# A change to a kernel

A Trainium2 kernel in raw Bass. Each change is traced through the code before it is run; then its result is given, and at the end why.

## The inputs

From the reference program:

~~~python
D_MODEL = 2048
BATCH = 1
SEQ = 256
DEPTH = 1
DEC_BATCH = 8
DEC_SEQ = 4
PAST_LEN = 2048
PAGE_SIZE = 128
N_BRANCH = 3
BRANCH_W = 3 * D_MODEL // 8
DK_A = 128
DV_A = 128
H_A = BRANCH_W // DV_A
CONV_W = 4
CHUNK_A = 64
DK_B = 64
DV_B = 128
H_B = BRANCH_W // DV_B
GLA_RANK = 16
GLA_NORMALIZER = 16.0
CHUNK_B = 16
N_C = 64
H_C = BRANCH_W // N_C
DECAY_LORA = 64
AAA_LORA = 64
GATE_LORA = 128
GN_EPS = 64e-5
D_FF = 5504
NORM_EPS = 1e-6
QKV_A = 2 * H_A * DK_A + H_A * DV_A
A_COLS = (QKV_A, H_A * DV_A, H_A, H_A)
B_COLS = (H_B * DK_B, H_B * DK_B, H_B * DV_B, H_B * DV_B, GLA_RANK)
C_COLS = (BRANCH_W, BRANCH_W, BRANCH_W, DECAY_LORA, AAA_LORA, GATE_LORA)
N_A = sum(A_COLS)
N_B = sum(B_COLS)
N_CC = sum(C_COLS)
N_GATE = N_BRANCH * D_MODEL
IN_COLS = (N_A, N_B, N_CC, N_GATE)
N_IN = sum(IN_COLS)
kernel_name = 'hybrid_gdn_gla_rwkv7_macaron_step'
~~~

The reference program's inputs, by name, type and shape:

~~~text
x_prompt: float32 [1, 256, 2048]
x_sample: float32 [8, 4, 2048]
state_gdn: float32 [1, 8, 6, 128, 128]
state_gdn_conv: float32 [1, 8, 3, 2304]
state_gla: float32 [1, 8, 6, 64, 128]
state_rwkv: float32 [1, 8, 12, 64, 64]
state_rwkv_shift: float32 [1, 8, 1, 2560]
w_in: float32 [1, 2048, 14108]
conv_a: float32 [1, 4, 2304]
a_log: float32 [1, 6]
dt_bias: float32 [1, 6]
gdn_norm: float32 [1, 128]
gla_gk_up: float32 [1, 16, 384]
gla_gk_bias: float32 [1, 384]
gla_norm: float32 [1, 128]
rwkv_mu: float32 [1, 2560]
rwkv_w0: float32 [1, 768]
rwkv_w_up: float32 [1, 64, 768]
rwkv_a0: float32 [1, 768]
rwkv_a_up: float32 [1, 64, 768]
rwkv_g_up: float32 [1, 128, 768]
rwkv_k_k: float32 [1, 768]
rwkv_k_a: float32 [1, 768]
rwkv_r_k: float32 [1, 768]
rwkv_ln_w: float32 [1, 768]
rwkv_ln_b: float32 [1, 768]
w_branch: float32 [1, 3, 768, 2048]
w_out: float32 [1, 2048, 2048]
norm_ff1: float32 [1, 2048]
w_ff1_up: float32 [1, 2048, 11008]
w_ff1_down: float32 [1, 5504, 2048]
norm_mix: float32 [1, 2048]
norm_ff2: float32 [1, 2048]
w_ff2_up: float32 [1, 2048, 11008]
w_ff2_down: float32 [1, 5504, 2048]
norm_final: float32 [2048]
~~~

## The kernel

This version passes the check below. Parts that the changes do not touch are left out, as marked.

~~~python
import math
from contextlib import ExitStack
import concourse.bass as bass
from concourse import mybir
F32 = mybir.dt.float32
F32R = mybir.dt.float32r
ALU = mybir.AluOpType
ACT = mybir.ActivationFunctionType
ADD, SUB, MUL = ALU.add, ALU.subtract, ALU.mult
P = 128
D = 2048
KD = D // P
TP, NSEQ, TS = 256, 8, 4
# ... lines 14 to 18 left out
BT = BW // P
# ... lines 20 to 26 left out
BLOCKS = ((0, 128, CP), (128, 128, CP), (256, 32, CS))
# ... lines 28 to 57 left out
    use, group = [0] * RING, 2
# ... lines 59 to 62 left out
        use = [u + p["times"] * c for u, c in zip(use, p["per"])]
# ... lines 64 to 73 left out
def build(nc, i, o):
    ctx = ExitStack()
    with ctx:
# ... lines 77 to 109 left out
        seqmask = fixed("seqmask", [32, NSEQ])
# ... lines 111 to 122 left out
        ybuf = ymap("ybuf", [P, 3 * BT, NT])
        YB, YA, YC = 0, BT, 2 * BT
# ... lines 125 to 142 left out
        ps = ctx.enter_context(nc.psum_tensor("ps", [P, 8, 512], F32))
# ... lines 144 to 304 left out
            def weave(units):
                for j, k in woven_units("pe", units):
                    name, it, s = WOVEN_SLOTS[j]
                    p, q, r = PLAN[name], s % RING, s % 4
                    if k == 0 and r == 0:
                        pe.wait_ge(acc_empty, p["group0"] + it * p["groups"] + s // 4)
                    if k == 0:
                        pe.wait_ge(lo_ready[q], use(p, s, it) + 2)
                    for c in range(2):
                        mm = three(ps[:, 6 + c, 0:NT], q, (2 * k + c) * P, xh[:, 4 * r + k, :],
                                   xl[:, 4 * r + k, :], r == 0 and k == 0, r == 3 and k == 3)
                    if k == 3:
                        mm.then_inc(multiplied[q], 1)
# ... lines 318 to 368 left out
        def act_program(act):
            def split(place):
# ... lines 371 to 373 left out
                act.activation(hi[:, q, :], raw[:, q, :], ACT.Copy).then_inc(hi_ready[q], 1)
            def phase(name):
                p = PLAN[name]
                size = {"up": 4, "do": p["n"], "br": 2}.get(name[0:2], 4)
                def body(it):
                    for s in range(p["n"]):
# ... lines 380 to 386 left out
                        if name.startswith("up"):
# ... lines 388 to 395 left out
                            act.activation(hidh[:, bass.ds(m, 1), :], prodt[:, 1:2, :],
                                           ACT.Copy).then_inc(hid_hi, 1)
# ... lines 398 to 401 left out
                        if name == "branch" and g % 3 == 2:
                            act.wait_ge(sem("gated"), it * 4 + 2 * (g // 3 + 1))
                            pair = bass.ds((it * 2 + g // 3) * 2, 2)
                            act.activation(xh[:, pair, :], merged[:, pair, :], ACT.Copy).then_inc(sem("merged_hi"), 1)
                turns(act, p, body, name == LAST)
            def weave(units):
                for j, k in woven_units("act", units):
                    name, it, s = WOVEN_SLOTS[j]
                    p, q = PLAN[name], s % RING
                    if k == 0:
                        split(ahead(p, s, it))
                    if k < 3 or s % 4 < 3:
                        continue
                    g = it * p["groups"] + s // 4
                    G = p["group0"] + g
                    n = G - PLAN["inA"]["group0"]
                    act.wait_ge(multiplied[q], use(p, s, it) + 2)
                    if n:
                        act.wait_ge(sem("kept_stored"), 16 * n)
                    else:
                        act.wait_ge(sem("consts"), 2)
                    if name == "inA":
                        act.activation(kept[:, :, GAP:SEQW], ps[:, 6:8, 0:TP], ACT.Copy)
                        act.activation(kept[:, :, SEQW:PW].rearrange("p c (b t) -> p c b t", t=GAP + TS)[:, :, :, GAP:],
                                       ps[:, 6:8, TP:NT].rearrange("p c (b t) -> p c b t", t=TS),
                                       ACT.Copy).then_inc(acc_empty, 1)
                        dst, src = projA[:, 2 * g:2 * g + 2, :], kept[:, :, :]
                    else:
                        act.activation(kept[:, :, 0:NT], ps[:, 6:8, 0:NT], ACT.Copy).then_inc(acc_empty, 1)
                        m = n - GROUPS_A
                        dst = (projB[:, 2 * m:2 * m + 2, :] if name != "gate" else
                               gatesD[:, g // 8, g % 8 * 2 * NT:(g % 8 * 2 + 2) * NT].rearrange("p (c t) -> p c t", c=2))
                        src = kept[:, :, 0:NT]
                    act.wait_ge(acc_empty, G + 1)
                    act.dma_start(dst, src).then_inc(sem("kept_stored"), 16)
# ... lines 437 to 453 left out
        def act_split(act, src, dst, n, done):
            for k in range(n):
                act.activation(dst[:, k, :], src[:, k, :], ACT.Copy).then_inc(done, 1)
        def act_setup(act):
            pass
        def act_norm(act, n):
# ... lines 460 to 464 left out
            def high(k):
                act.wait_ge(sem("normed_ready"), n * KD + k + 1)
                act.activation(xh[:, k, :], normed[:, k % 2, :], ACT.Copy).then_inc(sem("xn_hi"), 1)
# ... lines 468 to 574 left out
            def weave(units):
                for j, k in woven_units("dve", units):
                    name, it, s = WOVEN_SLOTS[j]
                    if k == 3:
                        split(ahead(PLAN[name], s, it))
# ... lines 580 to 654 left out
            def link(self, ins):
                self.n += 1
                ins.then_inc(sem(self.name), 1)
                self.eng.wait_ge(sem(self.name), self.n)
            def mark(self, ins, step):
                self.done[step] = self.done.get(step, 0) + 1
                ins.then_inc(sem(step), 1)
                if self.name != "pe_chain":
                    self.eng.wait_ge(sem(step), self.done[step])
            def need(self, step, by=1):
                self.needed[step] = self.needed.get(step, 0) + by
                self.eng.wait_ge(sem(step), self.needed[step])
# ... lines 667 to 673 left out
        proj = Map(arena0, y_c)("proj", [P, 24, PW])
        NEG = -math.exp(-0.5)
        def kind(b):
            t0, n, c = BLOCKS[b]
# ... lines 678 to 690 left out
        def maps_C(n, tag):
# ... lines 692 to 701 left out
            for k in ("kl", "bl", "rr", "aa"):
                t[k] = m(k + tag, [P, 3, n])
            for k in ("klT", "blT", "aT", "vT"):
# ... lines 705 to 707 left out
            for k in ("w", "zb", "nv", "z"):
                t[k] = (f if n == P else m)(k + tag, [P, 3, P])
            t["pl"] = m("pl" + tag, [P, 3, 8])
# ... lines 711 to 714 left out
            else:
                t["sd"] = m("sdC", [P, NSEQ, P])
                t["s0"] = m("s0C", [P, NSEQ, P])
# ... lines 718 to 723 stand in the diff
        wloraC = preC("wloraC", [P, BW])
        gupC = Map(y_c - BW * 4 - 64, y_c)("gupC", [P, BW])
# ... lines 726 to 737 left out
        def region(r, n, m, rows=None):
            rows = slice(0, n) if rows is None else rows
            return psf[rows, r * 1024:(r + 1) * 1024].rearrange("p (h t) -> p h t", t=P)[:, 0:6, 0:m]
# ... lines 741 to 744 left out
        def bc(ap, axis, size):
            ap = ap.unsqueeze(axis)
            shape = list(ap.shape)
            shape[axis] = size
            return ap.to_broadcast(shape)
# ... lines 750 to 837 left out
        U = dict(feat=6, hist=16, shift=60, rec=6, bfeat=4, lora=6, kk=8, prod=8, tok=2,
                 wz=2, z=1, scz=0, sco=2, s0t=1, ssz=1, sso=3, s8t=1, fin=4,
                 conv=4, head=8, gc=4, aprod=6, az=4, ascz=2, asco=3, assz=0, asso=2,
                 bgk=12, fin2=15, hn=12, afin=8, bfin=10, bprod=3, bsco=1, bsso=4)
# ... lines 842 to 883 left out
        def pe_mixC(pe, weave):
# ... lines 885 to 912 left out
            for b in range(3):
                m, n, c, nch, t0, _ = kind(b)
                t = tC[b // 2]
                for g in range(2):
                    p0 = 3 * g
# ... lines 918 to 954 left out
                    if n == P:
                        for j in range(nch):
# ... lines 957 to 962 left out
                            for p in range(3):
# ... lines 964 to 969 left out
                                pe.matmul(ps[:, 4, p * P:(p + 1) * P], t["blT"][u, p, :], t["z"][u, p, :], start=True, stop=False)
                                mm = pe.matmul(ps[:, 4, p * P:(p + 1) * P], t["klT"][u, p, :], t["vT"][u, p, :], start=False, stop=True)
# ... lines 972 to 980 left out
                    else:
                        for p in range(3):
                            e.eng.wait_ge(sem("C_sd"), 32 * (p0 + p + 1))
                            for k in range(NSEQ):
                                mm = pe.transpose(ps[:, k // 4, k % 4 * P:k % 4 * P + P], t["sd"][:, k, :], ident[:, :])
                            e.mark(mm, "C_s0t")
# ... lines 987 to 996 stand in the diff
                            e.need("ss_z_kept")
                            for par in range(2):
                                q, h = 3 * par + p, slice(64 * par, 64 * par + 64)
                                pe.matmul(ps[h, 5, 0:32], t["z"][0:32, p, h], t["qb"][0:32, q, :], start=True, stop=False, skip_group_check=True)
                                pe.matmul(ps[h, 5, 0:32], t["vT"][0:32, p, h], t["qk"][0:32, q, :], start=False, stop=True, skip_group_check=True)
# ... lines 1002 to 1009 stand in the diff
                            for k in range(NSEQ):
                                mm = pe.transpose(ps[:, k // 4, k % 4 * P:k % 4 * P + P], t["s0"][:, k, :], ident[:, :])
                            e.mark(mm, "C_s8t")
                            weave(U["s8t"])
# ... lines 1014 to 1016 left out
            for p in range(BT):
                mm = pe.matmul(ps[:, p, 0:NT], ones64[:, :], ybuf[:, YC + p, :], start=True, stop=True)
# ... lines 1019 to 1032 left out
            for p in range(BT):
                mm = pe.matmul(ps[:, p, 0:NT], gupC[:, p * P:(p + 1) * P], proj[:, 19, 0:NT], start=True, stop=True)
            e.mark(mm, "hn_sum")
# ... lines 1036 to 1041 stand in the diff
            rep = lambda k: v[:, :, :, k:k + 1].to_broadcast([P, tiles, nch, c])
            return v[:, :, :, 1:], v[:, :, :, 0:c], rep(c // 2), rep(c), v[:, :, :, c]
        def act_mixC(act, weave):
            e = on(act, "act_chain")
            e.need("last_turned")
            e.mark(act.activation(srowC[0:9, :], psf[0:9, 512:512 + N_C], ACT.Copy), "shift_rows")
            for k in range(20):
                m = (18, 19)[k] if k < 2 else k - 2
                e.need("shifted")
                e.link(act.activation(proj[:, m, 0:TP], shB[:, k % 2, 0:TP], ACT.Copy))
                e.mark(act.activation(proj[:, m, TP:NT].rearrange("p (b t) -> p b t", t=TS),
                                      shB[:, k % 2, TP:TP + NSEQ * 7].rearrange("p (b t) -> p b t", t=7)[:, :, GAP:],
                                      ACT.Copy), "compact")
# ... lines 1055 to 1069 left out
            for b in range(3):
                m, n, c, nch, t0, _ = kind(b)
                t = tC[b // 2]
                for g in range(2):
# ... lines 1074 to 1079 left out
                    act.activation(chunks(t["rr"][:, :, :], c), inc, ACT.Exp)
                    act.activation(chunks(t["aa"][:, :, :], c), exc, ACT.Exp)
                    e.mark(act.activation(t["pl"][:, :, 0:nch], last, ACT.Exp), "C_exps")
                    weave(U["feat"] + U["prod"])
                    e.need("C_tok")
                    for k, dst in enumerate(("klT", "blT", "aT", "vT")):
                        cp = act.activation(t[dst][0:n, :, :], ps[0:n, 2 + k, 0:3 * P].rearrange("p (h t) -> p h t", t=P), ACT.Copy)
                    e.mark(cp, "C_tok_kept")
                    weave(U["tok"] + sum(SOLVE[n]) + U["wz"] + U["z"])
                    if n == P:
                        for j in range(nch):
                            weave(U["scz"])
                            e.need("sc_os")
                            e.mark(act.activation(ybuf[:, YC + 3 * g:YC + 3 * g + 3, t0 + CP * j:t0 + CP * j + CP],
                                                  ps[:, 2, 0:3 * CP].rearrange("p (h t) -> p h t", t=CP), ACT.Copy), "sc_o_kept")
                            weave(U["sco"])
                    else:
# ... lines 1097 to 1103 stand in the diff
            weave(U["fin2"] + 2 * U["fin"])
        def act_norm_tail(e, act, tag, sq_):
            e.need("fin_eps")
            e.link(act.activation(sq_[:, :, :], sq_[:, :, :], ACT.Ln))
            e.mark(act.activation(sq_[:, :, :], sq_[:, :, :], ACT.Exp, scale=-0.5), "fin_rs")
        def dve_mixC(dve, weave):
# ... lines 1110 to 1155 left out
            for b in range(3):
                m, n, c, nch, t0, _ = kind(b)
# ... lines 1158 to 1161 left out
                for g in range(2):
                    p0 = 3 * g
                    inc, exc, mid, end, _ = cums(csC, p0, b)
                    C = lambda k: chunks(t[k][:, :, :], c)
                    A = lambda k: t[k][:, :, :]
                    e.link(dve.tensor_tensor(C("dm"), inc, mid, SUB))
                    e.link(dve.tensor_tensor(C("ai"), exc, mid, SUB))
                    e.mark(dve.tensor_tensor(C("kl"), end, inc, SUB), "diff")
                    e.need("C_exps")
                    r_, k_ = proj[:, p0:p0 + 3, t0:t0 + n], proj[:, 6 + p0:9 + p0, t0:t0 + n]
                    kk_, bb_ = kkC[:, p0:p0 + 3, t0:t0 + n], bbC[:, p0:p0 + 3, t0:t0 + n]
                    e.link(dve.tensor_tensor(A("ri"), r_, A("ri"), MUL))
                    e.link(dve.tensor_tensor(A("bi"), bb_, A("ki"), MUL))
                    e.link(dve.tensor_tensor(A("ki"), k_, A("ki"), MUL))
                    e.mark(dve.scalar_tensor_tensor(A("ai"), kk_, -1.0, A("ai"), MUL, MUL), "feat")
# ... lines 1177 to 1183 stand in the diff
                    for par in range(2):
                        q = slice(3 * par, 3 * par + 3)
                        mb = lambda k: bc(m[k][:, :], 1, 3)
# ... lines 1187 to 1191 left out
                        if par:
                            e.mark(ins, "mats")
# ... lines 1194 to 1197 left out
                    for par in range(2):
                        e.link(dve.tensor_tensor(t["qk"][0:n, 3 * par:3 * par + 3, :], parity(0, par, n, n), mb("ui"), MUL))
# ... lines 1200 to 1206 stand in the diff
                    e.mark(dve.tensor_copy(t["zb"][0:n, :, :], ps[0:n, 4, 0:3 * P].rearrange("p (h t) -> p h t", t=P)), "C_z_kept")
                    weave(U["z"])
                    if n == P:
                        for j in range(nch):
                            u = slice(CP * j, CP * j + CP)
                            e.need("sc_z")
                            e.mark(dve.tensor_tensor(t["z"][u, :, :], ps[u, 0, 0:3 * P].rearrange("p (h t) -> p h t", t=P),
                                                     t["zb"][u, :, :], ADD), "sc_z_kept")
                            for par in range(2):
                                h = slice(64 * par, 64 * par + 64)
                                e.link(dve.tensor_tensor(t["sw"][h, :, h], t["s"][h, g, :, h],
                                                         t["pl"][h, :, j:j + 1].to_broadcast([64, 3, 64]), MUL))
                            weave(U["scz"])
                            e.need("sc_os")
                            for par in range(2):
                                h = slice(64 * par, 64 * par + 64)
# ... lines 1223 to 1229 left out
                        if b == 1:
# ... lines 1231 to 1233 left out
                            for par in range(2):
                                h = slice(64 * par, 64 * par + 64)
# ... lines 1236 to 1241 left out
                    else:
                        for p in range(3):
                            e.need("C_s0t")
# ... lines 1245 to 1260 stand in the diff
                            yy = ybuf[:, YC + p0 + p, t0:t0 + n]
                            e.link(dve.tensor_tensor(yy, ps[:, 5, 0:32], yy, ADD))
                            e.need("C_s8t")
                            if p0 + p:
                                dve.wait_ge(sem("C_so8_stored"), p0 + p)
                            for par in range(2):
                                h = slice(64 * par, 64 * par + 64)
# ... lines 1268 to 1272 left out
                            weave(U["s8t"])
# ... lines 1274 to 1276 left out
            Y = ybuf[:, YC:YC + 6, :]
# ... lines 1278 to 1307 left out
        sqA = preA("sqA", [P, BT, NT])
        def maps_A(n, tag):
            m = Map(startA, y_a)
            t = recur_tiles(m, n, tag, 6, ("dt",))
            al = Map(startA, y_a)
            for k in ("w", "zb", "z"):
                t[k] = (al if n == P else m)(k + tag, [P, 6, P])
            for k in ("gb", "dd"):
                t[k] = (al if n == P else m)(k + tag, [P, 6, P])
            t["eg"] = (al if n == P else m)("eg" + tag, [P, 6, n])
            for k in ("kb", "kd", "vb"):
# ... lines 1319 to 1323 left out
            t["pl"] = m("pl" + tag, [P, 6, 8])
# ... lines 1325 to 1327 left out
            else:
                for k in range(2):
# ... lines 1330 to 1335 stand in the diff
        sqG = finA("sqG", [P, BT, NT])
        zgG = finA("zgG", [P, BT, NT])
# ... lines 1338 to 1360 left out
        def sample_states(pool, e, stored, t, count, tag, src, dst):
            def load(h):
                pool.dma_start(t["s0", h % 2][:, :, :], src(h)).then_inc(sem(f"{tag}_s0_{h % 2}"), 16)
            load(0)
            load(1)
            for h in range(count):
                e.need("s_new")
                pool.dma_start(dst(h), t["s0", h % 2][:, :, :]).then_inc(sem("out_stored"), 16)
# ... lines 1369 to 1374 left out
        def pe_mixA(pe, weave):
# ... lines 1376 to 1395 left out
            for b in range(3):
                m, n, c, nch, t0, _ = kind(b)
# ... lines 1398 to 1408 left out
                for h in range(6):
                    q_, k_ = proj[:, h, cols], proj[:, 6 + h, cols]
# ... lines 1411 to 1425 left out
                if n == P:
                    for j in range(nch):
                        u = slice(CP * j, CP * j + CP)
# ... lines 1429 to 1433 left out
                        for h in range(6):
                            oc = slice(h * CP, (h + 1) * CP)
                            pe.matmul(ps[:, 4, oc], t["s"][:, h, :], proj[:, h, t0 + CP * j:t0 + CP * j + CP], start=True, stop=False)
# ... lines 1437 to 1442 left out
                else:
                    for h in range(6):
# ... lines 1445 to 1453 stand in the diff
                        e.mark(pe.transpose(ps[0:32, 4, 0:P], t["zT"][:, :], ident[:, :]), "ss_zt")
                        e.need("ss_z_kept")
                        pe.matmul(ps[:, 5, 0:32], t["z"][0:32, h, :], t["dt"][0:32, h, :], start=True, stop=True)
                        for k in range(2):
                            mm = pe.matmul(ps[:, k, :].rearrange("p (b v) -> p b v", v=P), t["kd"][0:32, h, :],
                                           t["um"][:, 4 * k:4 * k + 4, :], start=True, stop=True)
# ... lines 1460 to 1463 left out
            pe_head_norm(e, pe, "A", sqG)
# ... lines 1465 to 1470 left out
        def act_mixA(act, weave):
# ... lines 1472 to 1490 left out
            for b in range(3):
                m, n, c, nch, t0, _ = kind(b)
# ... lines 1493 to 1497 left out
                act.activation(t["eg"][:, :, :], region(1, n, n, slice(0, P)), ACT.Exp)
                act.activation(t["pl"][:, :, 0:nch], region(1, n, n, slice(0, P)).rearrange("p h (j t) -> p h j t", t=c)[:, :, :, c - 1], ACT.Exp)
# ... lines 1500 to 1504 left out
                if n == P:
                    for j in range(nch):
                        weave(U["ascz"])
                        e.need("sc_os")
                        e.mark(act.activation(ybuf[:, YA:YA + 6, t0 + CP * j:t0 + CP * j + CP],
                                              ps[:, 4, 0:6 * CP].rearrange("p (h t) -> p h t", t=CP), ACT.Copy), "sc_o_kept")
                        weave(U["asco"])
# ... lines 1512 to 1518 stand in the diff
            e.link(act.activation(zgG[:, :, 0:TP], proj[:, 18:24, GAP:SEQW], ACT.Silu))
            for h in range(6):
                e.link(act.activation(zgG[:, h, TP:NT].rearrange("p (b t) -> p b t", t=TS),
                                      proj[:, 18 + h, SEQW:PW].rearrange("p (b t) -> p b t", t=7)[:, :, GAP:], ACT.Silu))
            act_norm_tail(e, act, "A", sqG)
            weave(U["afin"])
        def dve_mixA(dve, weave):
# ... lines 1526 to 1568 left out
            for b in range(3):
                m, n, c, nch, t0, _ = kind(b)
# ... lines 1571 to 1591 left out
                e.link(dve.tensor_tensor(T("dd"), region(1, n, n), bc(R("gc"), 2, n), SUB))
# ... lines 1593 to 1596 left out
                e.link(dve.tensor_tensor(T("dt"), T("dt"), bc(m["ui"][:, :], 1, 6), MUL))
                e.link(dve.tensor_tensor(T("dd"), T("dd"), bc(R("nb"), 2, n), MUL))
                e.link(dve.tensor_tensor(T("m16"), T("dd"), bc(m["l16"][:, :], 1, 6), MUL))
                if n == P:
                    e.link(dve.tensor_tensor(T("off"), T("dd"), bc(m["off"][:, :], 1, 6), MUL))
                e.link(dve.tensor_tensor(R("nb"), R("nb"), R("gc"), MUL))
                e.need("A_prod")
                e.link(dve.tensor_tensor(T("m16"), region(0, n, n), T("m16"), MUL))
                if n == P:
                    e.link(dve.tensor_tensor(T("off"), region(0, n, n), T("off"), MUL))
                e.link(dve.tensor_tensor(T("dt"), region(1, n, n), T("dt"), MUL))
# ... lines 1608 to 1620 stand in the diff
                    for j in range(nch):
                        u = slice(CP * j, CP * j + CP)
                        e.need("sc_z")
                        e.mark(dve.tensor_tensor(t["z"][u, :, :], region(0, n, P, u), t["zb"][u, :, :], ADD), "sc_z_kept")
                        s, sw = t["s"][:, :, :], t["sw"][:, :, :]
                        e.link(dve.tensor_tensor(sw, s, t["pl"][:, :, j:j + 1].to_broadcast([P, 6, P]), MUL))
                        weave(U["ascz"])
                        e.need("sc_os")
                        e.mark(dve.tensor_tensor(s, region(1, P, P), sw, ADD), "sc_s_kept")
                        weave(U["asco"])
# ... lines 1631 to 1644 stand in the diff
                        e.mark(dve.tensor_tensor(yy, ps[:, 5, 0:32], yy, ADD), "ss_s_kept")
            weave(U["afin"])
            dve.wait_ge(sem("s_stored"), 1)
            dve.nop().then_inc(sem("A_fin"), 1)
            dve_head_norm(e, dve, "A", sqG, zgG[:, :, :], YA, R_GDN)
            weave(U["afin"])
            dve.nop().then_inc(sem("mixer_done"), 1)
        def dve_head_norm(e, dve, tag, sq_, gate, y0, gain, meanwhile=None):
            Y = ybuf[:, y0:y0 + 6, :]
# ... lines 1654 to 1670 left out
        def maps_B(n, tag):
            m = Map(startB, y_at)
            t = {"qk": m("qk" + tag, [P, 6, n])}
            for k in ("dm", "ri", "ki", "kl", "rr"):
                t[k] = m(k + tag, [P, 3, n])
            t["klT"] = m("klT" + tag, [P, 3, P])
            t["vT"] = m("vT" + tag, [P, 6, P])
            t["pl"] = m("pl" + tag, [P, 3, 8])
            if n == P:
                t["s"] = m("sB", [P, 3, P])
                t["sw"] = m("swB", [P, 3, P])
            else:
# ... lines 1683 to 1688 stand in the diff
        def pool_B(pool, e, stored):
            pool.wait_ge(sem("mixer_done"), 2)
# ... lines 1691 to 1703 left out
        def pe_mixB(pe, weave):
# ... lines 1705 to 1712 left out
            for b in range(3):
                m, n, c, nch, t0, _ = kind(b)
# ... lines 1715 to 1729 left out
                if n == P:
                    for j in range(nch):
                        u = slice(CP * j, CP * j + CP)
                        for par in range(2):
                            h = slice(64 * par, 64 * par + 64)
                            for p in range(3):
                                q, oc = 3 * par + p, slice(p * CP, (p + 1) * CP)
                                pe.matmul(ps[:, par, oc], t["s"][h, p, :], t["rr"][h, p, u], start=True, stop=False)
                                pe.matmul(ps[:, par, oc], t["vT"][u, 2 * p + par, :], t["qk"][u, q, u], start=False, stop=True)
                                mm = pe.matmul(ps[h, 3, p * P:(p + 1) * P], t["klT"][u, p, h], t["vT"][u, 2 * p + par, :], start=True, stop=True)
# ... lines 1740 to 1742 left out
                        e.need("sc_o_kept")
                else:
# ... lines 1745 to 1755 stand in the diff
                            h = slice(64 * par, 64 * par + 64)
                            for k in range(2):
                                mm = pe.matmul(ps[h, 4 + k, :].rearrange("p (b v) -> p b v", v=P), t["klT"][0:32, p, h],
                                               t["vm"][:, par, 4 * k:4 * k + 4, :], start=True, stop=True)
                        e.mark(mm, "B_ss_os")
# ... lines 1761 to 1765 left out
        def act_mixB(act, weave):
# ... lines 1767 to 1771 left out
            for b in range(3):
                m, n, c, nch, t0, _ = kind(b)
# ... lines 1774 to 1779 left out
                act.activation(chunks(t["rr"][:, :, :], c), inc, ACT.Exp)
                e.mark(act.activation(t["pl"][:, :, 0:nch], last, ACT.Exp), "B_exps")
                weave(U["bfeat"])
                e.need("B_prod")
                act.activation(t["klT"][0:n, :, :], ps[0:n, 2, 0:3 * P].rearrange("p (h t) -> p h t", t=P), ACT.Copy)
                e.mark(act.activation(t["vT"][0:n, :, :], region(2, n, P), ACT.Copy), "B_tok_kept")
                weave(U["bprod"])
                if n == P:
                    for j in range(nch):
                        e.need("sc_os")
                        for par in range(2):
                            ins = act.activation(ybuf[:, YB + par:YB + 6:2, t0 + CP * j:t0 + CP * j + CP],
                                                 ps[:, par, 0:3 * CP].rearrange("p (h t) -> p h t", t=CP), ACT.Copy)
                        e.mark(ins, "sc_o_kept")
                        weave(U["bsco"])
                else:
# ... lines 1796 to 1802 stand in the diff
            e.need("B_fin")
            e.link(act.activation(proj[:, 12:18, 0:NT], proj[:, 12:18, 0:NT], ACT.Silu))
            split_y(act, Y_ORDER[0:2 * BT])
# ... lines 1806 to 1810 left out
        def split_y(act, tiles):
            for k in tiles:
                act.activation(yh[:, k, :], ybuf[:, k, :], ACT.Copy).then_inc(sem("y_hi"), 1)
        def dve_mixB(dve, weave):
# ... lines 1815 to 1824 left out
            for p in range(3):
                for c, lo_, hi_, s0, s1 in ((CP, 0, lead, 0, TP), (CS, lead, CW, TP, NT)):
                    e.link(dve.tensor_scalar(padB[:, lo_:hi_].rearrange("p (j t) -> p j t", t=c + 1)[:, :, 1:],
                                             gxB[:, p, s0:s1].rearrange("p (j t) -> p j t", t=c), 1.0 / 16, None, MUL))
                e.link(dve.tensor_tensor_scan(csB[:, p, :], notlead[:, :], padB[:, :], 0.0, MUL, ADD))
            e.link(dve.memset(tB[0]["s"][:, :, :], 0.0))
            for b in range(3):
                m, n, c, nch, t0, _ = kind(b)
# ... lines 1833 to 1839 left out
                C = lambda k: chunks(t[k][:, :, :], c)
                A = lambda k: t[k][:, :, :]
                e.link(dve.tensor_tensor(C("dm"), inc, mid, SUB))
                e.mark(dve.tensor_tensor(C("kl"), end, inc, SUB), "diff")
# ... lines 1844 to 1850 stand in the diff
                e.need("B_prod")
                for par in range(2):
                    ins = dve.tensor_tensor(t["qk"][0:n, 3 * par:3 * par + 3, :], parity(0, par, n, n), bc(m["ui"][:, :], 1, 3), MUL)
                    if par:
                        e.mark(ins, "mats")
# ... lines 1856 to 1859 left out
                if n == P:
                    for j in range(nch):
                        s, sw = t["s"][:, :, :], t["sw"][:, :, :]
                        e.link(dve.tensor_tensor(sw, s, t["pl"][:, :, j:j + 1].to_broadcast([P, 3, P]), MUL))
# ... lines 1864 to 1866 left out
                else:
                    for p in range(3):
                        for par in range(2):
                            ins = dve.tensor_tensor(t["vm"][:, par, :, :], bc(t["vT"][0:32, 2 * p + par, :], 1, NSEQ), bc(seqmask[:, :], 2, P), MUL)
                            if par:
                                e.mark(ins, "B_vm")
# ... lines 1873 to 1881 stand in the diff
                            yy = ybuf[:, YB + 2 * p + par, t0:t0 + n]
                            ins = dve.tensor_tensor(yy, ps[:, 2 + par, 0:32], yy, ADD)
                            if par:
                                e.mark(ins, "ss_s_kept")
# ... lines 1886 to 1890 left out
            def rest(k0, k1):
                for k in range(k0, k1):
                    y = Y_ORDER[k]
                    dve.wait_ge(sem("y_hi"), k + 1)
                    dve.tensor_tensor(yl[:, y, :], ybuf[:, y, :], yh[:, y, :].bitcast(F32), SUB).then_inc(sem("y_ready"), 1)
            dve_head_norm(e, dve, "B", sqB, proj[:, 12:18, 0:NT], YB, R_GLA, rest)
# ... lines 1897 to 1984 left out
    arrays, ins, outs = {}, {}, {}
# ... lines 1986 to 1988 left out
        ins[name] = nc.dram_tensor(f"in_{name}", a.shape, mybir.dt.from_np(a.dtype), kind="ExternalInput").ap()
# ... lines 1990 to 1994 left out
~~~

## The check

Each version is built for the chip and then run in the instruction-level simulator with its race detector on. The run must end, and the outputs must be finite and agree with the reference within bounds. A version can fail by a data race, a semaphore race, a deadlock, NaN or inf, wrong values, a read of memory that it has not written, or a refusal by the build. The simulator fills memory that was never written with NaN and refuses most reads of bytes that still belong to an earlier tile.

## Change 1, to the kernel above

~~~diff
--- before.py
+++ after.py
@@ -718,6 +718,7 @@
                 t["um"] = m("umC", [32, NSEQ, P])
                 t["vm"] = m("vmC", [32, NSEQ, P])
                 t["zT"] = m("zTC", [P, 32])
+                t["wr"] = m("wrC", [P, 3, 2 * 32])
                 t["so8"] = m("so8C", [P, NSEQ, 64])
             return t
         preC = Map(startC, y_c)
@@ -987,10 +988,13 @@
                             weave(U["s0t"])
                             e.need("C_s0_kept")
                             for k in range(NSEQ):
-                                u = slice(TS * k, TS * k + TS)
-                                pe.matmul(ps[:, 2, u], t["s0"][:, k, :], t["w"][:, p, u], start=True, stop=True)
-                                mm = pe.matmul(ps[:, 3, u], t["s0"][:, k, :], t["rr"][:, p, u], start=True, stop=True)
+                                u = slice(2 * TS * k, 2 * TS * k + 2 * TS)
+                                mm = pe.matmul(ps[:, 2, u], t["s0"][:, k, :], t["wr"][:, p, u], start=True, stop=True)
                             e.mark(mm, "ss_z")
+                            e.need("ss_v_kept")
+                            for k in range(2):
+                                out = ps[:, k, :].rearrange("p (b v) -> p b v", v=P)
+                                pe.matmul(out, t["klT"][0:32, p, :], t["vm"][:, 4 * k:4 * k + 4, :], start=True, stop=False)
                             weave(U["ssz"])
                             e.need("ss_zT_kept")
                             e.mark(pe.transpose(ps[0:32, 4, 0:P], t["zT"][:, :], ident[:, :]), "ss_zt")
@@ -1002,8 +1006,7 @@
                             for k in range(2):
                                 four = slice(4 * k, 4 * k + 4)
                                 out = ps[:, k, :].rearrange("p (b v) -> p b v", v=P)
-                                pe.matmul(out, t["blT"][0:32, p, :], t["um"][:, four, :], start=True, stop=False)
-                                mm = pe.matmul(out, t["klT"][0:32, p, :], t["vm"][:, four, :], start=False, stop=True)
+                                mm = pe.matmul(out, t["blT"][0:32, p, :], t["um"][:, four, :], start=False, stop=True)
                             e.mark(mm, "ss_os")
                             weave(U["sso"])
                             e.need("ss_s_kept")
@@ -1036,6 +1039,12 @@
             weave(U["fin"])
         def chunks(ap, c):
             return ap.rearrange("p h (j t) -> p h j t", t=c)
+        def seqs(ap):
+            return ap.rearrange("p (b t) -> p b t", t=TS)
+        def pairs(ap):
+            return ap.rearrange("p (b w t) -> p b w t", w=2, t=TS)
+        def pairs3(ap, k):
+            return ap.rearrange("p h (b w t) -> p h b w t", w=2, t=TS)[:, :, :, k, :]
         def cums(cs, p0, b, tiles=3):
             _, n, c, nch, _, c0 = kind(b)
             v = cs[:, p0:p0 + tiles, c0:c0 + nch * (c + 1)].rearrange("p h (j t) -> p h j t", t=c + 1)
@@ -1097,7 +1106,7 @@
                         for p in range(3):
                             weave(U["s0t"])
                             e.need("ss_z")
-                            e.mark(act.activation(ybuf[:, YC + 3 * g + p, t0:t0 + n], ps[:, 3, 0:32], ACT.Copy), "ss_o_kept")
+                            e.mark(act.activation(seqs(ybuf[:, YC + 3 * g + p, t0:t0 + n]), pairs(ps[:, 2, 0:64])[:, :, 1, :], ACT.Copy), "ss_o_kept")
                             weave(U["ssz"] + U["sso"] + U["s8t"])
             weave(U["rec"] + U["fin"])
             act_norm_tail(e, act, "C", sqF)
@@ -1177,7 +1186,10 @@
                     e.need("C_exps")
                     e.link(dve.tensor_tensor(A("bl"), bb_, A("kl"), MUL))
                     e.link(dve.tensor_tensor(A("kl"), k_, A("kl"), MUL))
-                    e.link(dve.tensor_tensor(A("rr"), r_, A("rr"), MUL))
+                    if n == P:
+                        e.link(dve.tensor_tensor(A("rr"), r_, A("rr"), MUL))
+                    else:
+                        e.link(dve.tensor_tensor(pairs3(t["wr"][:, :, :], 1), chunks(r_, TS), C("rr"), MUL))
                     e.link(dve.scalar_tensor_tensor(A("aa"), kk_, -1.0, A("aa"), MUL, MUL))
                     weave(U["feat"] + U["prod"])
                     e.need("C_prod")
@@ -1200,7 +1212,11 @@
                     e.need("so_mt")
                     dve_solve(dve, t, n, weave)
                     e.need("wz")
-                    e.link(dve.tensor_copy(t["w"][:, :, 0:n], ps[:, 0, :].rearrange("p (h t) -> p h t", t=P)[:, 0:3, 0:n]))
+                    w_ = ps[:, 0, :].rearrange("p (h t) -> p h t", t=P)[:, 0:3, 0:n]
+                    if n == P:
+                        e.link(dve.tensor_copy(t["w"][:, :, 0:n], w_))
+                    else:
+                        e.link(dve.tensor_copy(pairs3(t["wr"][:, :, :], 0), chunks(w_, TS)))
                     e.mark(dve.tensor_copy(t["nv"][0:n, :, :], ps[0:n, 2, 0:3 * P].rearrange("p (h t) -> p h t", t=P)), "wz_kept")
                     weave(U["wz"])
                     e.need("C_z")
@@ -1245,16 +1261,16 @@
                             e.mark(dve.tensor_copy(t["s0"][:, :, :], psf[:, 0:1024].rearrange("p (b v) -> p b v", v=P)), "C_s0_kept")
                             weave(U["s0t"])
                             dve.nop().then_inc(sem("C_sd_used"), 1)
+                            sm = bc(seqmask[:, :], 2, P)
+                            e.mark(dve.tensor_tensor(t["vm"][:, :, :], bc(t["vT"][0:32, p, :], 1, NSEQ), sm, MUL), "ss_v_kept")
                             e.need("ss_z")
-                            e.mark(dve.tensor_copy(t["zT"][:, :], ps[:, 2, 0:32]), "ss_zT_kept")
+                            e.mark(dve.tensor_copy(seqs(t["zT"][:, :]), pairs(ps[:, 2, 0:64])[:, :, 0, :]), "ss_zT_kept")
+                            e.link(dve.tensor_tensor(t["s0"][:, :, :], t["s0"][:, :, :], bc(t["pl"][:, p, :], 2, P), MUL))
                             e.need("ss_zt")
                             e.link(dve.tensor_tensor(t["z"][0:32, p, :], ps[0:32, 4, 0:P], t["zb"][0:32, p, :], ADD))
-                            sm = bc(seqmask[:, :], 2, P)
-                            e.link(dve.tensor_tensor(t["um"][:, :, :], bc(t["z"][0:32, p, :], 1, NSEQ), sm, MUL))
-                            e.mark(dve.tensor_tensor(t["vm"][:, :, :], bc(t["vT"][0:32, p, :], 1, NSEQ), sm, MUL), "ss_z_kept")
+                            e.mark(dve.tensor_tensor(t["um"][:, :, :], bc(t["z"][0:32, p, :], 1, NSEQ), sm, MUL), "ss_z_kept")
                             weave(U["ssz"] + U["sso"])
                             e.need("ss_os")
-                            e.link(dve.tensor_tensor(t["s0"][:, :, :], t["s0"][:, :, :], bc(t["pl"][:, p, :], 2, P), MUL))
                             e.mark(dve.tensor_tensor(t["s0"][:, :, :], psf[:, 0:1024].rearrange("p (b v) -> p b v", v=P),
                                                      t["s0"][:, :, :], ADD), "ss_s_kept")
                             e.need("ss_o_kept")
@@ -1330,6 +1346,7 @@
                     t["s0", k] = m(f"s0A{k}", [P, NSEQ, P])
                 t["um"] = m("umA", [32, NSEQ, P])
                 t["zT"] = m("zTA", [P, 32])
+                t["wr"] = m("wrA", [P, 6, 2 * 32])
             return t
         tA = [maps_A(P, "Ap"), maps_A(32, "As")]
         finA = Map(startA, y_a)
@@ -1445,9 +1462,8 @@
                         pe.wait_ge(sem(f"A_s0_{h % 2}"), 16 * (h // 2 + 1))
                         s0 = t["s0", h % 2]
                         for k in range(NSEQ):
-                            u = slice(TS * k, TS * k + TS)
-                            pe.matmul(ps[:, 2, u], s0[:, k, :], t["w"][:, h, u], start=True, stop=True)
-                            mm = pe.matmul(ps[:, 3, u], s0[:, k, :], proj[:, h, t0 + TS * k:t0 + TS * k + TS], start=True, stop=True)
+                            u = slice(2 * TS * k, 2 * TS * k + 2 * TS)
+                            mm = pe.matmul(ps[:, 2, u], s0[:, k, :], t["wr"][:, h, u], start=True, stop=True)
                         e.mark(mm, "ss_z")
                         weave(U["assz"])
                         e.need("ss_zT_kept")
@@ -1512,7 +1528,7 @@
                 else:
                     for h in range(6):
                         e.need("ss_z")
-                        e.mark(act.activation(ybuf[:, YA + h, t0:t0 + n], ps[:, 3, 0:32], ACT.Copy), "ss_o_kept")
+                        e.mark(act.activation(seqs(ybuf[:, YA + h, t0:t0 + n]), pairs(ps[:, 2, 0:64])[:, :, 1, :], ACT.Copy), "ss_o_kept")
                         weave(U["assz"] + U["asso"])
             weave(U["afin"])
             e.need("A_fin")
@@ -1608,13 +1624,20 @@
                 e.link(dve.tensor_tensor(t["kb"][0:n, :, :], region(2, n, P), bc(R("nb"), 2, P), MUL))
                 e.link(dve.tensor_tensor(t["kd"][0:n, :, :], region(2, n, P), bc(R("gd"), 2, P), MUL))
                 q_ = proj[:, 0:6, t0:t0 + n]
-                e.mark(dve.tensor_tensor(q_, q_, t["eg"][:, :, :], MUL), "mats")
+                if n == P:
+                    e.mark(dve.tensor_tensor(q_, q_, t["eg"][:, :, :], MUL), "mats")
+                else:
+                    e.mark(dve.tensor_tensor(pairs3(t["wr"][:, :, :], 1), chunks(q_, TS), chunks(t["eg"][:, :, :], TS), MUL), "mats")
                 weave(U["aprod"])
                 e.need("so_mt")
                 e.link(dve.tensor_tensor(t["vb"][0:n, :, :], region(0, n, P), bc(R("be"), 2, P), MUL))
                 dve_solve(dve, t, n, weave)
                 e.need("wz")
-                e.link(dve.tensor_copy(t["w"][:, :, 0:n], region(0, n, n, slice(0, P))))
+                w_ = region(0, n, n, slice(0, P))
+                if n == P:
+                    e.link(dve.tensor_copy(t["w"][:, :, 0:n], w_))
+                else:
+                    e.link(dve.tensor_copy(pairs3(t["wr"][:, :, :], 0), chunks(w_, TS)))
                 e.mark(dve.tensor_copy(t["zb"][0:n, :, :], region(1, n, P)), "wz_kept")
                 weave(U["az"])
                 if n == P:
@@ -1631,14 +1654,14 @@
                 else:
                     for h in range(6):
                         e.need("ss_z")
-                        e.mark(dve.tensor_copy(t["zT"][:, :], ps[:, 2, 0:32]), "ss_zT_kept")
+                        e.mark(dve.tensor_copy(seqs(t["zT"][:, :]), pairs(ps[:, 2, 0:64])[:, :, 0, :]), "ss_zT_kept")
+                        s0 = t["s0", h % 2][:, :, :]
+                        e.link(dve.tensor_tensor(s0, s0, bc(t["pl"][:, h, :], 2, P), MUL))
                         e.need("ss_zt")
                         e.link(dve.tensor_tensor(t["z"][0:32, h, :], ps[0:32, 4, 0:P], t["zb"][0:32, h, :], ADD))
                         e.mark(dve.tensor_tensor(t["um"][:, :, :], bc(t["z"][0:32, h, :], 1, NSEQ), bc(seqmask[:, :], 2, P), MUL), "ss_z_kept")
                         weave(U["assz"] + U["asso"])
                         e.need("ss_os")
-                        s0 = t["s0", h % 2][:, :, :]
-                        e.link(dve.tensor_tensor(s0, s0, bc(t["pl"][:, h, :], 2, P), MUL))
                         e.mark(dve.tensor_tensor(s0, psf[:, 0:1024].rearrange("p (b v) -> p b v", v=P), s0, ADD), "s_new")
                         e.need("ss_o_kept")
                         yy = ybuf[:, YA + h, t0:t0 + n]
@@ -1683,6 +1706,7 @@
                 for k in range(2):
                     t["s0", k] = m(f"s0B{k}", [P, NSEQ, P])
                 t["vm"] = m("vmB", [32, 2, NSEQ, P])
+                t["rr2"] = m("rr2B", [P, 3, 2 * 32])
             return t
         tB = [maps_B(P, "Bp"), maps_B(32, "Bs")]
         sqB = Map(startB, y_at)("sqB", [P, BT, NT])
@@ -1745,11 +1769,12 @@
                     for p in range(3):
                         pe.wait_ge(sem(f"B_s0_{p % 2}"), 16 * (p // 2 + 1))
                         s0 = t["s0", p % 2]
+                        for k in range(NSEQ):
+                            u = slice(2 * TS * k, 2 * TS * k + 2 * TS)
+                            mm = pe.matmul(ps[:, 0, u], s0[:, k, :], t["rr2"][:, p, u], start=True, stop=True)
+                        e.mark(mm, "B_ss_z")
                         for par in range(2):
-                            h, q = slice(64 * par, 64 * par + 64), 3 * par + p
-                            for k in range(NSEQ):
-                                u = slice(TS * k, TS * k + TS)
-                                pe.matmul(ps[:, par, u], s0[h, k, :], t["rr"][h, p, u], start=True, stop=True)
+                            q = 3 * par + p
                             pe.matmul(ps[:, 2 + par, 0:32], t["vT"][0:32, 2 * p + par, :], t["qk"][0:32, q, :], start=True, stop=True)
                         e.need("B_vm")
                         for par in range(2):
@@ -1796,7 +1821,7 @@
                     for p in range(3):
                         e.need("B_ss_os")
                         for par in range(2):
-                            ins = act.activation(ybuf[:, YB + 2 * p + par, t0:t0 + n], ps[:, par, 0:32], ACT.Copy)
+                            ins = act.activation(seqs(ybuf[:, YB + 2 * p + par, t0:t0 + n]), pairs(ps[:, 0, 0:64])[:, :, par, :], ACT.Copy)
                         e.mark(ins, "B_ss_o")
                         weave(U["bsso"])
             weave(U["bfin"])
@@ -1844,7 +1869,14 @@
                 e.need("B_exps")
                 q_, k_ = proj[:, 0:3, t0:t0 + n], proj[:, 3:6, t0:t0 + n]
                 e.link(dve.scalar_tensor_tensor(A("ri"), q_, 64 ** -0.5, A("ri"), MUL, MUL))
-                e.link(dve.scalar_tensor_tensor(A("rr"), q_, 64 ** -0.5, A("rr"), MUL, MUL))
+                if n == P:
+                    e.link(dve.scalar_tensor_tensor(A("rr"), q_, 64 ** -0.5, A("rr"), MUL, MUL))
+                else:
+                    e.link(dve.memset(t["rr2"][:, :, :], 0.0))
+                    for par in range(2):
+                        h = slice(64 * par, 64 * par + 64)
+                        e.link(dve.scalar_tensor_tensor(pairs3(t["rr2"][h, :, :], par), chunks(proj[h, 0:3, t0:t0 + n], TS), 64 ** -0.5,
+                                                        chunks(t["rr"][h, :, :], TS), MUL, MUL))
                 e.link(dve.tensor_tensor(A("ki"), k_, A("ki"), MUL))
                 e.mark(dve.tensor_tensor(A("kl"), k_, A("kl"), MUL), "feat")
                 weave(U["bfeat"])
@@ -1873,9 +1905,10 @@
                             else:
                                 e.link(ins)
                         weave(U["bsso"])
-                        e.need("B_ss_os")
+                        e.need("B_ss_z")
                         s0 = t["s0", p % 2][:, :, :]
                         e.link(dve.tensor_tensor(s0, s0, bc(t["pl"][:, p, :], 2, P), MUL))
+                        e.need("B_ss_os")
                         e.mark(dve.tensor_tensor(s0, psf[:, 2048:3072].rearrange("p (b v) -> p b v", v=P), s0, ADD), "s_new")
                         e.need("B_ss_o")
                         for par in range(2):
~~~

### Trace

1. The diff, in order.
 - C maps: new `wr` [P,3,64].
 - `pe_mixC`: two 4-column matmuls (banks 2 and 3) become one 8-column matmul in bank 2. A new wait on `ss_v_kept` precedes the `klT` by `vm` matmuls into banks 0 and 1, and the `blT` matmuls now accumulate with start=False.
 - Helpers `seqs`, `pairs`, `pairs3`.
 - `act_mixC`: the output copy moves from bank 3 to bank 2.
 - `dve_mixC`: `rr` and `w` are written into `wr`; `vm` is built earlier; `zT` is read from paired columns; the `s0` scaling moves earlier.
 - A: `wr` [P,6,64], the same pairing, scaling earlier, and ACT on bank 2.
 - B: `rr2` [P,3,64] with zero halves, full-height matmuls into bank 0, new semaphore `B_ss_z`, scaling after it.

2. Index check of the pairing. `pairs3` with w=2 and t=4 over 64 columns gives b=8, so slot k of sequence b starts at column 8b+4k. For b=0, `w` sits in 0..3 and the query in 4..7; for b=3, in 24..27 and 28..31; for b=7, in 56..59 and 60..63. The PE slice is `slice(2 * TS * k, 2 * TS * k + 2 * TS)`: 0:8, 24:32, 56:64. `pairs(ps[:, 2, 0:64])` picks w=0 for `zT` and w=1 for `ybuf`. Values agree.

3. Who writes `wr` before the PE reads it? In C the query half is a linked DVE write before `weave(U["feat"] + U["prod"])`, and the `w` half is linked before the mark `wz_kept`. The `ss_z` matmuls follow `need("C_s0_kept")`, a DVE mark later than both. In A, half 1 carries the mark `mats` and half 0 precedes `wz_kept`. DVE passes through the links in order. The PE's wait on `wz_kept` is left out, but the old `w` copy used that same mark. Both halves are filled, so no NaN column arises.

4. Does A lose a value by leaving `proj` unscaled? The old sample matmul read `proj[:, h, t0 + TS * k:...]`, and the diff replaces that reader. The prompt blocks retain the in-place product under `if n == P`.

5. Does the accumulation in banks 0 and 1 of C survive? The PE order for p=0 is: `s0t` transposes into banks 0 and 1, the wait for `C_s0_kept`, eight matmuls into bank 2, `ss_v_kept` reaches 1, then `klT` with start=True to banks 0 and 1. The transpose to bank 4 and the pairs to bank 5 follow, then `blT` with start=False to banks 0 and 1. `weave` writes `ps[:, 6 + c, ...]`. The Trainium skill's PSUM page says first_mm clears bits only in its own bank and the quadrants it writes, so the bits set by `klT` remain and `blT` adds. The sum is the old sum with its terms exchanged.

6. `vm` lifetime: DVE writes it for p=1 after `ss_os` of p=0. That mark sits on a matmul issued after the `klT` matmuls, and matmuls complete in program order. DVE does not wait on anything behind `ss_v_kept` before marking it, so no cycle forms there.

7. The early scaling of `s0`: in C and A it follows `e.need("ss_z")`, whose increment is on the last matmul reading `s0`. The next PE use in C is after `ss_s_kept`. In A, `pool_A` reloads only after `s_new`, marked later. In B, `B_ss_z` is on the eighth matmul reading `s0`; the later ones read `vT`, `qk`, `klT` and `vm`. For p=0,1,2 the counts are 1,2,3 on both sides. No overwrite under a reader.

8. B values: partitions 0 to 63 fill slot 0 and 64 to 127 fill slot 1; the memset is linked before both. A contraction over 128 rows then adds zeros from the other head. `proj[h, ...]`, `t["rr"][h, ...]` and the output start in the same quadrant. The `scalar_tensor_tensor` operands have shape [64,3,8,4]. In storage `rr2` merges to 24 by 4, `proj` to 3 by 32 and `rr` to one run. The Trainium skill does not give this instruction's dimension limit, so a small build risk is left.

9. Space: 768, 1536 and 768 bytes per partition are added. The map ends are left out, so the total cannot be formed.

10. Next, the readers of bank 2 after `ss_z` in C. ACT: `e.need("ss_z")`, then a copy from `pairs(ps[:, 2, 0:64])[:, :, 1, :]`. DVE: the mark `ss_v_kept`, `e.need("ss_z")`, then `tensor_copy(... pairs(ps[:, 2, 0:64])[:, :, 0, :])`. Before the change ACT read bank 3 and DVE read bank 2. Is anything ordering the new pair? ACT does not wait on `ss_zT_kept`; the PE does. DVE waits on `ss_o_kept` only after `ss_s_kept`, well past its own read. For p=0 both are released by `ss_z`=1, for p=1 by 2, and for g=1, p=2 by 6. Both reads cover partitions 0..127, hence all four quadrants. The columns differ, but the bank × quadrant is the same.

11. The Trainium skill's PSUM page states that two different engines on one bank × quadrant at once raise `PSUM_COLLISION`, with ScalarE read against VectorE read included and disjoint columns included, and that colliding readers mostly get wrong data. No wait separates the two reads.

12. A repeats it: ACT `need("ss_z")` then bank 2 slot 1; DVE `need("ss_z")` then bank 2 slot 0, for h=0..5. In B ACT reads bank 0 alone while DVE reads banks 2, 3, 4 and 5, so B is free of it.

13. Does the PE rewrite bank 2 under ACT? In C the next `ss_z` matmuls need `C_s0_kept`, which DVE marks after its previous `need("ss_o_kept")`. That is closed for p=0 to 1.

14. Weighing: the arithmetic, lifetimes and semaphore counts hold. The standing fault is the unordered ACT and DVE reading of bank 2, present on every schedule as a missing order in C and in A. Behind it rank the unknown space and the operand dimensions of the B instruction. What stays uncertain is whether the detector counts two reads as a bank conflict. The forecast is a reported PSUM bank conflict.

Verdict before the run: it fails with a data race (chance of passing: 33 in 100).

### Result

The version failed with a data race.

~~~text
PsumBankConflict: PSUM bank conflict (core 0): Activation READ(ps) and the earlier DVE READ(ps) both use PSUM bank 2, partitions 0-31, and nothing orders them: the earlier instruction is DVE instruction #1030 and engine Activation is only synchronized with DVE instructions through #1028.
Prior Instruction I-7389 : DVE TensorCopy wait:S[ss_z]>=1 out=[dt.float32@zTC_164_set:[[32, 128], [1, 32]]] in=[dt.float32@ps_set+1024:[[4096, 128], [8, 8], [1, 4]]]  update:S[ss_zT_kept]++1
Current Instruction I-4164 : ACT Activation wait:S[ss_z]>=1 out=[dt.float32@ybuf_79_set+3712:[[5184, 128], [1, 32]]] in=[dt.float32@ps_set+1028:[[4096, 128], [8, 8], [1, 4]], 0, 1, 0] func=ActivationFunctionType.Copy  update:S[ss_o_kept]++1
~~~

## Trying a fix

Steps 10 to 12 found it. The message's DVE `TensorCopy` into `zTC` is instruction #1030; ACT, synchronized through #1028, copies from `ps_set+1028` in bank 2. Both wait only for `ss_z`. ACT must also wait for `ss_zT_kept`, in C and in A.

~~~diff
--- before.py
+++ after.py
@@ -1107,4 +1107,5 @@
                             weave(U["s0t"])
                             e.need("ss_z")
+                            e.need("ss_zT_kept")
                             e.mark(act.activation(seqs(ybuf[:, YC + 3 * g + p, t0:t0 + n]), pairs(ps[:, 2, 0:64])[:, :, 1, :], ACT.Copy), "ss_o_kept")
                             weave(U["ssz"] + U["sso"] + U["s8t"])
@@ -1529,4 +1530,5 @@
                     for h in range(6):
                         e.need("ss_z")
+                        e.need("ss_zT_kept")
                         e.mark(act.activation(seqs(ybuf[:, YA + h, t0:t0 + n]), pairs(ps[:, 2, 0:64])[:, :, 1, :], ACT.Copy), "ss_o_kept")
                         weave(U["assz"] + U["asso"])
~~~

ACT now reads bank 2 after the DVE copy completes. Both sides count six in C and six in A. DVE reaches `ss_zT_kept` without needing the same round's `ss_o_kept`, so no cycle forms. No space is added. The remaining risk is a later fault hidden by the first, above all in B, where the rewritten bank 0 sequence has left-out waits around it. Passing is likely. Chance of passing: 80 in 100.

The patched version read memory that it had not written, or went out of bounds.

~~~text
RuntimeError: Attempt to read data for sbuf tensor gkupB_231 (id: 188) accessed memory that's potentially conflicting with
  - wrA_227 (line 82, 
~~~

### A second try, on top of the first

The bank conflict is no longer reported; the message, cut after "line 82, ", shows another fault, which step 9 left open. A read of `gkupB_231` touches bytes also held by `wrA_227`. Change 1 appends `t["wr"] = m("wrA", [P, 6, 2 * 32])` after `zTA`, so the sample map grows by 6 * 64 * 4 = 1536 bytes per partition. The growth likely reaches the place of `gkupB`, whose left-out load likely comes before `wrA` is written. This repair is to hold `wr` inside the old span without moving `s0A0` or `s0A1`. `t["w"]` offers that: for n = 32 it is its own [P, 6, P] tile, its old copy and matmuls used columns 0 to 31, and change 1 no longer fills it there. Columns 64 to 127 give exactly 64 per head.

~~~diff
--- before.py
+++ after.py
@@ -1348,5 +1348,5 @@
                 t["um"] = m("umA", [32, NSEQ, P])
                 t["zT"] = m("zTA", [P, 32])
-                t["wr"] = m("wrA", [P, 6, 2 * 32])
+                t["wr"] = t["w"][:, :, P - 2 * 32:P]
             return t
         tA = [maps_A(P, "Ap"), maps_A(32, "As")]
~~~

The A map returns to its old end, so `gkupB` keeps its bytes and no other A tile moves. `pairs3` splits only the innermost 64 columns, which stay contiguous, and each matmul still reads eight adjacent columns. Risks are a left-out full-width use of the sample `w` between `mats` and the matmuls, and a similar overlap from `wrC` or `rr2B`, whose map ends are not printed. Passing is more likely than not. Chance of passing: 70 in 100.

The patched version passed the check.

The run confirms both cures together: ACT's wait for `ss_zT_kept` orders the bank 2 reads, and `wr` inside `t["w"]` adds no bytes to A. The wait in A was not tested alone, and the patched version was not run on a chip. It gives up the overlap of the two copies and a separate `wrA`. The place of `gkupB` and the idleness of columns 64 to 127 were guesses at left-out lines. No other place to mend shows in the printed lines.

## Why change 1 failed

Two engines that access one bank × quadrant at the same time collide, reads against reads and disjoint columns included, as step 11 states; the message reports that nothing orders the two reads. Before the change ACT read `ps[:, 3, 0:32]` while DVE read bank 2, so separate banks protected the pair.

The second fault has its own rule: a tile added to a map takes bytes that another tensor may hold, and a tensor that is still to be read must keep its bytes. Before the change A's sample map ended after `zTA`.

A chip would be harmed by the first fault if the reads overlap in time: error 1004, and readers mostly get wrong data. No chip run is shown.

The trace in hindsight. The forecast was right, by the right cause. Step 10 decided it by listing both readers of bank 2 released by `ss_z`, and step 11 supplied the rule. The doubt in step 14, whether the detector counts two reads, is settled: it does. The operand-dimension doubt in step 8 is settled for the build and the simulator, since the patched version passed with that instruction unchanged. The space left open in step 9 hid a real second fault, in A's map, which showed only once the bank conflict was ordered; the `wrC` and `rr2B` tiles stayed and passed. Step 12's repeat of the fault in A was not reported alone; the patched version orders it as well. The words of step 14 that the lifetimes hold are borne out for `vm` and `s0`, which steps 6 and 7 checked, but they do not hold for the bytes of `gkupB`. Step 3 rested on a left-out PE wait for `wz_kept`, and step 13 checked the rewrite of bank 2 in C only.

To carry over. When a change packs two matmul results into one PSUM bank, list every engine that reads or writes that bank after the shared semaphore. Two engines that access the same bank × quadrant need an order between them, even for reads of disjoint columns, and a release by the same semaphore value gives none. When a change also adds a tile to a map, check what lies past the map's old end: a build that succeeds does not show that those bytes are free.
